# A change to a kernel

A Trainium2 kernel in raw Bass. Each change is traced through the code before it is run; then its result is given, and at the end why.

## The inputs

From the reference program:

~~~python
D_MODEL = 2048
BATCH = 1
SEQ = 256
DEPTH = 2
N_MIXERS = 2
N_HEADS = 16
Q_LORA = 512
KV_LORA = 512
QK_NOPE = 128
QK_ROPE = 64
V_HEAD = 128
QK_HEAD = QK_NOPE + QK_ROPE
ROPE_THETA = 10000.0
Q_BLOCK = 128
POOL_WINDOWS = (2, 4, 8, 16)
N_POOL_GROUPS = len(POOL_WINDOWS)
POOL_GROUP = D_MODEL // N_POOL_GROUPS
D_FF = 4 * D_MODEL
EPS = 1e-6
N_ATTN_LAYERS = (DEPTH + 1) // 2
N_POOL_LAYERS = DEPTH // 2
kernel_name = "hybrid_mla_multiscale_pool_sqrelu"
_drawn_inputs = setup_inputs
def setup_inputs(seed: int = 0) -> dict:
    key = jax.random.key(seed)
    ks = jax.random.split(key, 16)
    f32 = jnp.float32
    def nrm(k, shape, fan_in):
        return jax.random.normal(k, shape, f32) * (fan_in ** -0.5)
    def gain(k, shape):
        return 1.0 + 0.05 * jax.random.normal(k, shape, f32)
    na, nb, nl = N_ATTN_LAYERS, N_POOL_LAYERS, DEPTH
    return {
        "x": jax.random.normal(ks[0], (BATCH, SEQ, D_MODEL), f32),
        "positions": jnp.broadcast_to(jnp.arange(SEQ, dtype=jnp.int32), (BATCH, SEQ)),
        "ln_mix": gain(ks[1], (nl, D_MODEL)),
        "ln_mlp": gain(ks[2], (nl, D_MODEL)),
        "w_dqkv": nrm(ks[3], (na, D_MODEL, Q_LORA + KV_LORA + QK_ROPE), D_MODEL),
        "q_norm": gain(ks[4], (na, Q_LORA)),
        "kv_norm": gain(ks[5], (na, KV_LORA)),
        "w_uq": nrm(ks[6], (na, Q_LORA, N_HEADS * QK_HEAD), Q_LORA),
        "w_ukv": nrm(ks[7], (na, KV_LORA, N_HEADS * (QK_NOPE + V_HEAD)), KV_LORA),
        "w_o": nrm(ks[8], (na, N_HEADS * V_HEAD, D_MODEL), N_HEADS * V_HEAD),
        "w_pool": nrm(ks[9], (nb, N_POOL_GROUPS, POOL_GROUP, POOL_GROUP), POOL_GROUP),
        "pool_scale": gain(ks[10], (nb, D_MODEL)),
        "w_up": nrm(ks[11], (nl, D_MODEL, D_FF), D_MODEL),
        "w_down": nrm(ks[12], (nl, D_FF, D_MODEL), D_FF),
        "final_norm": gain(ks[13], (D_MODEL,)),
    }
def setup_inputs(seed=0):
    import zlib
    import numpy as np
    out = dict(_drawn_inputs(seed))
    spreads = {}
    factors = {'q_norm': 5.788, 'kv_norm': 3.883, 'pool_scale': 5.312}
    for name, (base, spread) in spreads.items():
        noise = np.random.default_rng([zlib.crc32(name.encode()), seed]).standard_normal(out[name].shape)
        drawn = base * np.exp(spread * noise) if base else spread * noise
        out[name] = __import__('jax').numpy.asarray(drawn.astype(out[name].dtype))
    for name, factor in factors.items():
        out[name] = (out[name] * factor).astype(out[name].dtype)
    return out
~~~

## The kernel

This version passes the check below. Parts that the changes do not touch are left out, as marked.

~~~python
import math
from contextlib import ExitStack
import numpy as np
import concourse.bass as bass
from concourse import mybir
F32 = mybir.dt.float32
F32R = mybir.dt.float32r
I32 = mybir.dt.int32
ALU = mybir.AluOpType
ACT = mybir.ActivationFunctionType
P = 128
D_MODEL = 2048
SEQ = 256
NT = SEQ // P
KT = D_MODEL // P
N_HEADS = 16
LORA = 512
LT = LORA // P
NOPE = 128
ROPE = 64
HALF = ROPE // 2
QK_HEAD = NOPE + ROPE
V_HEAD = 128
GH = 4
GROUPS = N_HEADS // GH
# ... lines 26 to 34 left out
SLABS = D_MODEL // COLS
FF_SLABS = D_FF // COLS
FB = COLS // P
U_DQKV = 0
U_ATT = U_DQKV + 2 * KT // 2
U_WO = U_ATT + 8 * GROUPS
U_MLP = (U_WO + SLABS * KT // 2, 0)
# ... lines 42 to 52 left out
GAIN_COL = (0, 2 * KT, KT, 3 * KT)
Q_GAIN = 4 * KT
N_GAINS = 4 * KT + 2 * LT
# ... lines 56 to 61 left out
def trunk(nc, x, positions, ln_mix, ln_mlp, w_dqkv, q_norm, kv_norm, w_uq, w_ukv, w_o,
          w_pool, pool_scale, w_up, w_down, final_norm, shape_consts, band_consts, out):
    ctx = ExitStack()
    with ctx:
        def sb(name, shape, dt=F32):
            return ctx.enter_context(nc.sbuf_tensor(name, shape, dt))
        def sem(name):
            return ctx.enter_context(nc.semaphore(name))
        resid = sb("resid", [P, NT, D_MODEL])
# ... lines 71 to 73 left out
        xt = sb("xt", [P, KT, 2 * SEQ], F32R)
        xt2 = sb("xt2", [P, KT, 2 * SEQ], F32R)
        mid = sb("mid", [P, 2, FB, 2 * SEQ], F32R)
        scratch = sb("scratch", [P, 2 * D_MODEL])
# ... lines 78 to 82 left out
        consts = sb("consts", [P, 3 * P + 1])
        gain_col = sb("gain_col", [P, N_GAINS])
        small = sb("small", [P, 96])
        ps = ctx.enter_context(nc.psum_tensor("ps", [P, 8, COLS], F32))
        ident = consts[:, 0:P]
        causal = consts[:, P:3 * P]
        inv_freq = consts[:, 3 * P:3 * P + 1]
        latent_t = mid[:, :, :, :].rearrange("p a b c -> p (a b) c")
        q_t = xt2[:, 0:4, :]
        k_t = xt2[:, 4:8, :]
        v_hi = xt2[:, 8:10, :]
        v_lo = xt2[:, 10:12, :]
        qr_t = xt2[:, 12:14, :]
        kr_t = xt2[:, 14:16, :]
        turned_into = (xt, xt2, xt, xt2)
        latent = scratch[:, 0:2 * NT * LORA].rearrange("p (t n) -> p t n", t=NT)
        tail_raw = early[:, 0:KT * ROPE].rearrange("p (k c) -> p k c", k=KT)
        tail_hi = q_t[:, 0:2, :].rearrange("p a (k c) -> p (a k) c", c=ROPE)
        tail_lo = q_t[:, 2:4, :].rearrange("p a (k c) -> p (a k) c", c=ROPE)
        k_rope = early[:, KT * ROPE:KT * ROPE + 512].rearrange("p (t a r j) -> p t a r j", t=NT, a=2, r=4)
        pos_i = early[:, 8 * P:8 * P + SEQ].bitcast(I32)
        gain_rows = early[0:N_GAINS, 11 * P:12 * P]
# ... lines 105 to 107 left out
        fold_s = [scratch[:, s * 1024:(s + 1) * 1024].rearrange("p (b n) -> p b n", b=FB) for s in (2, 3)]
        rot_b = scratch[:, 1024:1536].rearrange("p (a n) -> p a n", a=2)
        rot_x = scratch[:, 1536:2048].rearrange("p (a n) -> p a n", a=2)
        rot_c = scratch[:, 3072:3584].rearrange("p (a n) -> p a n", a=2)
        rot_s = scratch[:, 3584:4096].rearrange("p (a n) -> p a n", a=2)
        squares_out = scratch[:, 1024:2048].rearrange("p (t n) -> p t n", t=NT)
        pool_gained = scratch[:, 0:1024].rearrange("p (t n) -> p t n", t=NT)
        pool_sums = [scratch[:, s * 1024:(s + 1) * 1024].rearrange("p (t n) -> p t n", t=NT) for s in (2, 3)]
        result = scratch[:, :].rearrange("p (t n) -> p t n", t=NT)
        sumsq = small[:, 0:8].rearrange("p (t s) -> p t s", t=NT)
# ... lines 118 to 132 left out
        consts_in, gains_in, pos_in, tail_in = sem("consts_in"), sem("gains_in"), sem("pos_in"), sem("tail_in")
# ... lines 134 to 136 left out
        gains_turned, gains_ready, eps_set = sem("gains_turned"), sem("gains_ready"), sem("eps_set")
# ... lines 138 to 147 left out
        c_scaled, c_turned, ct_hi_made, ct_made = sem("c_scaled"), sem("c_turned"), sem("ct_hi_made"), sem("ct_made")
        kr_copied, kr_turned = sem("kr_copied"), sem("kr_turned")
        table_step, angles_made, tables_made = sem("table_step"), sem("angles_made"), sem("tables_made")
        rot_low, rot_step, rot_made, rot_hi, rotated = (sem("rot_low"), sem("rot_step"), sem("rot_made"),
                                                        sem("rot_hi"), sem("rotated"))
        r_summed = sem("r_summed")
        q_low, q_summed, q_hi, q_made = sem("q_low"), sem("q_summed"), sem("q_hi"), sem("q_made")
        k_low, k_summed, k_hi, k_made = sem("k_low"), sem("k_summed"), sem("k_hi"), sem("k_made")
# ... lines 156 to 159 left out
        o_done, o_low, o_summed, o_hi, o_made = (sem("o_done"), sem("o_low"), sem("o_summed"),
# ... lines 161 to 163 left out
        @block.sync
        def _(sp):
            def load(c, source, dyn=0, width=COLS):
                if c >= RAW_SLOTS:
                    sp.wait_ge(lo_made, 2 * (c - RAW_SLOTS) + 2 + dyn)
# ... lines 169 to 180 stand in the diff
                         .rearrange("(k p) n -> p k n", p=P)).then_inc(tail_in, 16)
            uq = rows(w_uq[0], 0).rearrange("p k (h c) -> p k h c", h=N_HEADS)
            ukv = rows(w_ukv[0], 0).rearrange("p k (h c) -> p k h c", h=N_HEADS)
            def load_heads(c, w, h0, c0, width, dyn, h_dyn):
                if c >= RAW_SLOTS:
                    sp.wait_ge(lo_made, 2 * (c - RAW_SLOTS) + 2 + dyn)
                for k in range(LT):
                    dst = weight_raw[:, c % RAW_SLOTS, k, 0:GH * width].rearrange("p (h c) -> p h c", h=GH)
                    sp.dma_start(dst, w[:, k, bass.ds(h_dyn + h0, GH), c0:c0 + width]).then_inc(
# ... lines 190 to 195 left out
            with sp.Fori(0, GROUPS) as g:
                load_group(U_ATT // 2, g * 8, g * GH)
            for slab in range(SLABS):
                for c in range(4):
                    load(U_WO // 2 + 4 * slab + c, rows(w_o[0], 4 * P * c)[:, :, slab * COLS:(slab + 1) * COLS])
# ... lines 201 to 208 left out
            def load_mlp(layer):
                c = U_MLP[layer] // 2
                load_up(layer, c, 0)
                with sp.Fori(0, FF_SLABS // 2 - 1) as i:
# ... lines 213 to 221 left out
            for g in range(SLABS):
                load(U_POOL // 2 + g, rows(w_pool[0, g], 0))
            load_mlp(1)
            for half in range(2):
                cols = slice(half * D_MODEL // 2, (half + 1) * D_MODEL // 2)
                for t, made in enumerate((final_t0, final_t1)):
                    sp.wait_ge(made, half + 1)
                    sp.dma_start(out[0, t * P:(t + 1) * P, cols], result[:, t, cols]).then_inc(out_done, 16)
            sp.wait_ge(out_done, 16 * 2 * NT)
        @block.gpsimd
        def _(pool):
            pool.dma_start(pos_i, positions.to_broadcast([P, SEQ])).then_inc(pos_in, 16)
            pool.dma_start(row_gain[:, :], pool_scale.to_broadcast([P, D_MODEL])).then_inc(scale_in, 16)
            pool.wait_ge(probs_turned, GROUPS)
# ... lines 236 to 240 left out
            for s in range(SLABS - 1):
                pool.wait_ge(squared, NT * (4 * SLABS + s + 1))
                for t in range(NT):
# ... lines 244 to 248 left out
        def raw_ready(v):
            c = v // 2
            per = lambda j: 16 * LT if U_ATT // 2 <= j < U_WO // 2 else 16
# ... lines 252 to 256 left out
        def is_rope(v):
            return U_ATT <= v < U_WO and (v - U_ATT) % 8 in (4, 5)
        @block.scalar
        def _(act):
# ... lines 261 to 272 left out
            def position(k, dyn=0, raw_dyn=0):
                split(k + LEAD, dyn, raw_dyn)
            def squares(n, s):
# ... lines 276 to 279 left out
                if n + s > 0:
                    act.wait_ge(squared, NT * (SLABS * n + s))
                if n > 0 and s == 0:
                    act.wait_ge(totalled, n)
                for t in range(NT):
# ... lines 285 to 288 left out
                nc.scalar.activation(root, total, ACT.Sqrt, bias=eps, scale=1.0 / D_MODEL).then_inc(rooted, 1)
            def turn_hi(n, s):
                for k in range(4 * s, 4 * s + 4):
                    act.wait_ge(turned, 8 * n + k // 2 + 1)
                    bank = TURN_BANK[n][s] + k // 2 % 2
# ... lines 294 to 300 stand in the diff
                                         scale=rstd[:, t:t + 1], accum_out=c_sumsq[:, j, t:t + 1]).then_inc(c_squared, 1)
                act.wait_ge(c_squared, 2 * j + 2)
                nc.scalar.activation(c_root[:, j, :], c_sumsq[:, j, :], ACT.Sqrt, bias=eps,
                                     scale=1.0 / LORA).then_inc(c_rooted, 1)
                act.wait_ge(c_scale_made, j + 1)
# ... lines 306 to 316 stand in the diff
                nc.scalar.copy(fold_b[side], ps[:, 4 * side:4 * side + 4, SEQ:2 * SEQ]).then_inc(low, 1)
# ... lines 318 to 328 stand in the diff
            for s in range(SLABS):
# ... lines 330 to 336 stand in the diff
            for k in range(U_DQKV + 4, U_ATT):
                position(k)
                if k == 5:
                    act.wait_ge(tail_in, 16)
                    nc.scalar.copy(tail_hi, tail_raw).then_inc(tail_hi_made, 1)
                if k == 6:
                    act.wait_ge(angles_made, 1)
                    for a in range(2):
                        nc.scalar.activation(sin_t[:, a, :], rot_c[:, 0, :], ACT.Sin).then_inc(tables_made, 1)
# ... lines 346 to 353 stand in the diff
                    last = nc.scalar.activation(k_rope[:, t, :, r, :],
# ... lines 355 to 370 stand in the diff
                nc.scalar.copy(v_hi[:, :, :], ps[:, 6:8, :]).then_inc(v_hi_made, 1)
            def exps(g, dyn=0):
                act.wait_ge(neg_max_made, g + 1 + dyn)
                for h in range(GH):
                    for t in range(NT):
                        i = NT * h + t
                        part = probs[:, h, SCORE_COLS[t][0]:SCORE_COLS[t][1]]
                        nc.scalar.activation(part, part, ACT.Exp, bias=neg_max[:, i:i + 1], scale=SCALE,
                                             accum_out=row_sum[:, i:i + 1]).then_inc(exp_made, 1)
            def pt_round(g, dyn=0):
# ... lines 381 to 423 stand in the diff
                    squares(1, (k - U_WO) // 8 - 1)
                    turn_hi(1, (k - U_WO) // 8 - 1)
            def mlp(layer, norm_index):
                s0 = layer * FF_SLABS
                def up(b, s, dyn=0, raw_dyn=0):
                    side = 0 if s == 0 else 1
                    for k in range(8):
                        position(b + k, dyn, raw_dyn)
# ... lines 432 to 436 left out
                def square_hi(s, s_dyn=0):
                    round_hi(s0 + s, s_dyn, up_squared, mid[:, s % 2, :, 0:SEQ], fold_s[1], up_hi)
                def down(b, s_up, dyn=0, raw_dyn=0, s_dyn=0):
                    for k in range(8):
                        position(b + k, dyn, raw_dyn)
# ... lines 442 to 462 left out
            for k in range(U_POOL, U_MLP[1]):
                position(k)
# ... lines 465 to 479 left out
            act.wait_ge(gained, NT * SLABS)
            for half in range(2):
                cols = slice(half * D_MODEL // 2, (half + 1) * D_MODEL // 2)
                nc.scalar.activation(result[:, 0, cols], resid[:, 0, cols], ACT.Copy,
                                     scale=rstd[:, 0:1]).then_inc(final_t0, 1)
        @block.vector
        def _(dve):
            def as_f32(a):
                return a.bitcast(F32)
            def split(v, dyn=0):
# ... lines 490 to 492 left out
                if is_rope(v):
                    for (dst, src), (hi, _) in zip(rope_views(weight_lo, v, raw_of(v)),
                                                   rope_views(weight_hi, v, raw_of(v))):
                        last = nc.vector.tensor_tensor(dst, src, as_f32(hi), ALU.subtract)
                else:
                    last = nc.vector.tensor_tensor(weight_lo[:, v % LEAD, :, :], raw_of(v),
                                                   as_f32(weight_hi[:, v % LEAD, :, :]), ALU.subtract)
                last.then_inc(lo_made, 1)
            def position(k, dyn=0):
                split(k + LEAD, dyn)
            def mean_square(n):
                dve.wait_ge(squared, NT * SLABS * (n + 1))
# ... lines 505 to 516 left out
            def turn_lo(n, s):
                for k in range(4 * s, 4 * s + 4):
                    dve.wait_ge(xt_hi_made, KT * n + k // 2 * 2 + 2)
# ... lines 520 to 525 left out
            def c_norm(j):
                dve.wait_ge(c_rooted, j + 1)
                nc.vector.reciprocal(c_rstd[:, j, :], c_root[:, j, :]).then_inc(c_rstd_made, 1)
                dve.wait_ge(c_rstd_made, j + 1)
                nc.vector.tensor_tensor(c_scale[:, j, :], c_rstd[:, j, :], rstd, ALU.mult).then_inc(c_scale_made, 1)
                for k in range(LT):
                    dve.wait_ge(ct_hi_made, LT * j + k // 2 * 2 + 2)
# ... lines 533 to 539 stand in the diff
                steps = [0]
                def then_wait(instruction):
                    steps[0] += 1
                    instruction.then_inc(table_step, 1)
                    dve.wait_ge(table_step, steps[0])
                angle, turns, r = rot_s[:, 0, :], rot_s[:, 1, :], rot_c[:, 0, :]
                shifted, wrap = rot_c[:, 1, :], rot_s[:, 0, :]
                dve.wait_ge(pos_in, 16)
                dve.wait_ge(consts_in, 16)
# ... lines 549 to 553 left out
                                                         op0=ALU.mult, op1=ALU.add))
                for part in (TWO_PI_B, TWO_PI_C):
                    then_wait(nc.vector.scalar_tensor_tensor(out=r, in0=turns, scalar=-part, in1=r,
                                                             op0=ALU.mult, op1=ALU.add))
                then_wait(nc.vector.tensor_scalar(shifted, r, 0.5 * math.pi, None, ALU.add))
                then_wait(nc.vector.tensor_scalar(wrap, shifted, math.pi, -2.0 * math.pi, ALU.is_gt, ALU.mult))
# ... lines 560 to 565 stand in the diff
                nc.vector.tensor_tensor(rot_x[:, 0, :], rot_c[:, 0, :], rot_s[:, 1, :], ALU.subtract)
                nc.vector.tensor_tensor(rot_x[:, 1, :], rot_c[:, 1, :], rot_s[:, 0, :],
                                        ALU.add).then_inc(rot_made, 1)
                dve.wait_ge(rot_hi, n + 1 + dyn)
                nc.vector.tensor_tensor(dst[:, :, SEQ:2 * SEQ], rot_x, as_f32(dst[:, :, 0:SEQ]),
                                        ALU.subtract).then_inc(rotated, 1)
            def fold_sum(n, dyn, low, summed, side):
                dve.wait_ge(low, n + 1 + dyn)
                nc.vector.tensor_tensor(fold_s[side], ps[:, 4 * side:4 * side + 4, 0:SEQ], fold_b[side],
                                        ALU.add).then_inc(summed, 1)
            def subtract_hi(n, dyn, value, dst, hi, made):
# ... lines 577 to 593 stand in the diff
                                        ALU.subtract).then_inc(v_made, 1)
            def mask_scores(g, dyn=0):
                for h in range(GH):
                    if h % 2 == 0:
                        dve.wait_ge(scores_done, 2 * g + h // 2 + 1 + dyn * 2)
                        nc.vector.memset(step_mark[:, h // 2:h // 2 + 1], 0.0)
                    for t in range(NT):
                        lo, hi = SCORE_COLS[t]
                        i = NT * h + t
                        nc.vector.tensor_tensor_reduce(
                            out=probs[:, h, lo:hi], in0=ps[:, 4 + h, lo:hi], in1=causal[:, (1 - t) * P:2 * P],
                            scale=1.0, scalar=-3.4e38, op0=ALU.add, op1=ALU.max,
                            accum_out=row_max[:, i:i + 1]).then_inc(scores_masked, 1)
                dve.wait_ge(scores_masked, 8 * (g + 1) + dyn * 8)
                nc.vector.tensor_scalar(neg_max, row_max, -SCALE, None, ALU.mult).then_inc(neg_max_made, 1)
            def normalise(g, dyn=0):
                dve.wait_ge(exp_made, 8 * (g + 1) + dyn * 8)
                nc.vector.reciprocal(inv_sum, row_sum).then_inc(inv_made, 1)
                dve.wait_ge(inv_made, g + 1 + dyn)
                for h in range(GH):
                    for t in range(NT):
                        i = NT * h + t
                        part = probs[:, h, SCORE_COLS[t][0]:SCORE_COLS[t][1]]
                        nc.vector.tensor_scalar(part, part, inv_sum[:, i:i + 1], None, ALU.mult).then_inc(probs_made, 1)
            def pt_low(g, dyn=0):
                dve.wait_ge(pt_hi_made, 2 * (g + 1) + dyn * 2)
                nc.vector.tensor_tensor(p_t[:, :, 2 * P:4 * P], ps[:, 0:4, 0:2 * P], as_f32(p_t[:, :, 0:2 * P]),
# ... lines 621 to 650 stand in the diff
                    dve.wait_ge(slab_read, s + s_dyn)
                for t in range(NT):
                    cols = resid[:, t, n * COLS:(n + 1) * COLS]
                    sums = ps[:, bank + 2 * (n % 2) + t, :]
                    if scale is None:
                        last = nc.vector.tensor_tensor(cols, sums, cols, ALU.add)
                    else:
                        last = nc.vector.scalar_tensor_tensor(out=cols, in0=sums, scalar=scale[:, t:t + 1],
# ... lines 659 to 661 left out
            for s in range(SLABS):
                if s == 0:
                    dve.wait_ge(gains_ready, 1)
# ... lines 665 to 668 left out
            for k in range(U_DQKV + 4, U_ATT):
                position(k)
# ... lines 671 to 673 left out
                    dve.wait_ge(tail_hi_made, 1)
                    nc.vector.tensor_tensor(tail_lo, tail_raw, as_f32(tail_hi), ALU.subtract).then_inc(tail_made, 1)
                if k == 7:
                    dve.wait_ge(rstd_made, 1)
                    c_norm(0)
# ... lines 679 to 701 stand in the diff
                add_slab(U_WO + 8 * n + 7, S_WO + n, n, 4)
                if n >= 1:
                    turn_lo(1, n - 1)
            def mlp(layer, norm_index):
                s0 = layer * FF_SLABS
                def up(b, s, dyn=0, s_dyn=0):
                    side = 0 if s == 0 else 1
                    for k in range(8):
                        position(b + k, dyn)
# ... lines 711 to 714 left out
                    nc.vector.tensor_tensor(fold_s[0], ps[:, 4 * side:4 * side + 4, 0:SEQ], fold_b[0],
                                            ALU.add).then_inc(up_summed, 1)
                def square(s, s_dyn=0):
                    dve.wait_ge(up_summed, s0 + s + 1 + s_dyn)
                    nc.vector.scalar_tensor_tensor(out=fold_s[1], in0=fold_s[0], scalar=0.0, in1=fold_s[0],
                                                   op0=ALU.max, op1=ALU.mult).then_inc(up_squared, 1)
                def square_low(s, s_dyn=0):
                    subtract_hi(s0 + s, s_dyn, fold_s[1], mid[:, s % 2, :, :], up_hi, up_made)
                def down(b, s, s_up, dyn=0, s_dyn=0):
                    for k in range(8):
                        position(b + k, dyn)
# ... lines 726 to 747 left out
            def add_pooled(g):
# ... lines 749 to 751 left out
                for t in range(NT):
                    nc.vector.tensor_tensor(pool_gained[:, t, :], ps[:, 4 + 2 * (g % 2) + t, :],
                                            row_gain[:, g * COLS:(g + 1) * COLS], ALU.mult).then_inc(pool_scaled, 1)
                dve.wait_ge(pool_scaled, NT * (g + 1))
# ... lines 756 to 765 left out
            for k in range(U_POOL, U_MLP[1]):
                position(k)
# ... lines 768 to 776 left out
            dve.wait_ge(squared, NT * SLABS * 5)
# ... lines 778 to 780 left out
            for t in range(NT):
# ... lines 782 to 784 left out
            dve.wait_ge(gained, NT * SLABS)
# ... lines 786 to 790 left out
        def _(pe):
            mm = nc.tensor.matmul
            def token_unit(k, source, tile, bank, first, last, dyn=0):
                pe.wait_ge(lo_made, k + 1 + dyn)
                s = k % LEAD
                for j in range(2):
                    for t in range(NT):
# ... lines 798 to 800 left out
                        mm(o, hi, weight_hi[:, s, j, :], start=first and j == 0, stop=False)
                        mm(o, hi, weight_lo[:, s, j, :], start=False, stop=False)
                        end = mm(o, lo, weight_hi[:, s, j, :], start=False, stop=last and j == 1)
                end.then_inc(unit_used, 1)
            def weight_unit(k, source, tile, bank, first, last, dyn=0, blocks=FB):
                pe.wait_ge(lo_made, k + 1 + dyn)
                s = k % LEAD
                for j in range(2):
                    for f in range(blocks):
                        w_hi = weight_hi[:, s, j, f * P:(f + 1) * P]
                        w_lo = weight_lo[:, s, j, f * P:(f + 1) * P]
                        both = (w_hi, source[:, tile + j, :], ps[:, bank + f, :])
                        high = (w_lo, source[:, tile + j, 0:SEQ], ps[:, bank + f, 0:SEQ])
                        order = (high, both) if j == 1 else (both, high)
                        for i, (w, m, o) in enumerate(order):
                            end = mm(o, w, m, start=first and j == 0 and i == 0, stop=last and j == 1 and i == 1)
                end.then_inc(unit_used, 1)
            def turn(n, s):
                if n == 0:
                    pe.wait_ge(x_in[s], 16)
                else:
                    pe.wait_ge(slab_read, ADDED_BEFORE[n] + s + 1)
                if s == 2:
                    xt_ready(n, 3)
                if n == 2 and s == 3:
                    xt_ready(n, 7)
                for b in range(2):
                    for a in range(2):
                        f = s * COLS + (2 * b + a) * P
                        for t in range(NT):
                            end = nc.tensor.transpose(
                                ps[:, TURN_BANK[n][s] + b, a * SEQ + t * P:a * SEQ + (t + 1) * P],
                                resid[:, t, f:f + P], ident)
                    end.then_inc(turned, 1)
            def xt_ready(n, k):
                pe.wait_ge(xt_made, KT * n + k + 1)
            def c_turn(j):
                pe.wait_ge(c_scaled, NT * (j + 1))
                for b in range(2):
# ... lines 840 to 863 stand in the diff
                    hi, lo = xt[:, k, t * P:(t + 1) * P], xt[:, k, SEQ + t * P:SEQ + (t + 1) * P]
                    o = ps[:, 4 + t, 0:ROPE]
                    mm(o, hi, tail_hi[:, k, :], start=k == 0, stop=False)
# ... lines 867 to 883 stand in the diff
                    weight_unit(b + u, latent_t, LT + 2 * u, 4, u == 0, u == 1, i * 8)
            def project_rope(g, i=0):
                pe.wait_ge(k_summed, g + 1 + i)
                b = U_ATT + 8 * g + 4
                for u in range(2):
                    weight_unit(b + u, latent_t, 2 * u, 4, u == 0, u == 1, i * 8, blocks=2)
            def project_v(g, i=0):
                b = U_ATT + 8 * g + 6
                for u in range(2):
                    token_unit(b + u, latent_t, LT + 2 * u, 6, u == 0, u == 1, i * 8)
            def scores(g, i=0):
                pe.wait_ge(q_made, g + 1 + i)
                pe.wait_ge(k_made, g + 1 + i)
                pe.wait_ge(rotated, g + 2 + i)
                for h in range(GH):
                    if h == 2:
                        pe.wait_ge(v_made, g + 1 + i)
                    for t in range(NT):
                        lo, hi = SCORE_COLS[t]
                        o, keys = ps[:, 4 + h, lo:hi], (t + 1) * P
                        def three(rows, q, k, start, stop):
                            q_hi, q_lo = q[rows, t * P:(t + 1) * P], q[rows, SEQ + t * P:SEQ + (t + 1) * P]
                            k_hi, k_lo = k[rows, 0:keys], k[rows, SEQ:SEQ + keys]
                            mm(o, q_hi, k_hi, start=start, stop=False)
                            mm(o, q_hi, k_lo, start=False, stop=False)
                            return mm(o, q_lo, k_hi, start=False, stop=stop)
                        three(slice(0, P), q_t[:, h, :], k_t[:, h, :], True, False)
                        rows = slice(h * HALF, (h + 1) * HALF)
                        three(rows, qr_t[:, 0, :], kr_t[:, 0, :], False, False)
                        end = three(rows, qr_t[:, 1, :], kr_t[:, 1, :], False, True)
                    if h % 2 == 1:
                        end.then_inc(scores_done, 1)
            def turn_probs(g, i=0):
                pe.wait_ge(probs_made, 8 * (g + 1) + i * 8)
                pe.wait_ge(q_summed, min(g + 2, GROUPS) + i)
                for h in range(GH):
                    for c in (0, P, 2 * P):
                        end = nc.tensor.transpose(ps[:, h, c:c + P], probs[:, h, c:c + P], ident)
                end.then_inc(probs_turned, 1)
            def values(g, i=0):
                pe.wait_ge(pt_made, 2 * (g + 1) + i * 2)
                pe.wait_ge(v_made, g + 1 + i)
                for h in range(GH):
# ... lines 927 to 931 left out
                    end = mm(halves[:, :, P:2 * P], v_hi[:, 1, c],
                             p_t[:, h, 4 * P:6 * P].rearrange("p (a n) -> p a n", a=2), start=False, stop=True)
                end.then_inc(o_done, 1)
            def attention_step(g, i=0):
                scores(g, i)
                if g > 0:
                    pe.wait_ge(o_summed, g + i)
                project_q(g + 1, i)
                pe.wait_ge(scores_masked, 8 * (g + 1) + i * 8)
                project_k(g + 1, i)
                turn_probs(g, i)
                project_rope(g + 1, i)
# ... lines 944 to 950 stand in the diff
            project_v(0)
            attention_step(0)
            with pe.Fori(0, GROUPS - 2) as i:
                attention_step(1, i)
            scores(GROUPS - 1)
            turn_probs(GROUPS - 1)
            values(GROUPS - 1)
            pe.wait_ge(o_made, GROUPS)
            for n in range(SLABS):
# ... lines 960 to 963 left out
                if n >= 1:
                    turn(1, n - 1)
            def mlp(layer, norm_index):
                s0 = layer * FF_SLABS
                def up(b, s, dyn=0, s_dyn=0):
                    if s >= 2:
                        pe.wait_ge(up_summed, s0 + s + s_dyn)
                    for u in range(8):
                        if s == 0:
                            xt_ready(norm_index, max(2 * u + 1, 11))
                        weight_unit(b + u, xt2, 2 * u, 0 if s == 0 else 4, u == 0, u == 7, dyn)
                        if s == 0 and u == 1:
                            turn(norm_index, SLABS - 1)
                def down(b, s, dyn=0, s_dyn=0, closing=False):
                    pe.wait_ge(up_made, s0 + s + 1 + s_dyn)
                    for n in range(SLABS):
# ... lines 980 to 983 left out
                        if closing and n >= 1:
                            turn(2, n - 1)
# ... lines 986 to 1001 left out
            def pool_products(g):
                xt_ready(2, LT * g + LT - 1)
# ... lines 1004 to 1007 left out
                for u in range(2):
                    token_unit(U_POOL + 2 * g + u, xt, LT * g + 2 * u, 2 * (g % 2), u == 0, u == 1)
            def pool_windows(g):
                pe.wait_ge(pool_copied, g + 1)
                if g == 0:
                    pe.wait_ge(bands_scaled, NT)
                    xt_ready(2, KT - 1)
# ... lines 1015 to 1023 left out
            turn(2, SLABS - 1)
# ... lines 1025 to 1029 left out
            turn(3, 0)
            pool_windows(2)
            pe.wait_ge(pool_copied, 4)
            turn(3, 1)
            pool_windows(3)
            turn(3, 2)
            mlp(1, 3)
_INS = ["x", "positions", "ln_mix", "ln_mlp", "w_dqkv", "q_norm", "kv_norm", "w_uq", "w_ukv", "w_o",
        "w_pool", "pool_scale", "w_up", "w_down", "final_norm"]
def shape_constants():
# ... lines 1040 to 1043 left out
    first = np.concatenate([np.eye(P, dtype=np.float32), causal, np.tile(inv_freq, P // HALF)[:, None]], axis=1)
# ... lines 1045 to 1050 left out
    return np.ascontiguousarray(first), np.ascontiguousarray(second)
def kernel(**inputs):
# ... lines 1053 to 1056 left out
    consts, bands = shape_constants()
    given = [(name, np.ascontiguousarray(inputs[name])) for name in _INS]
    for name, a in given + [("shape_consts", consts), ("band_consts", bands)]:
        arrays[f"in_{name}"] = a
        args.append(nc.dram_tensor(f"in_{name}", a.shape, mybir.dt.from_np(a.dtype), kind="ExternalInput").ap())
# ... lines 1062 to 1065 left out
~~~

## The check

Each version is built for the chip and then run in the instruction-level simulator with its race detector on. The run must end, and the outputs must be finite and agree with the reference within bounds. A version can fail by a data race, a semaphore race, a deadlock, NaN or inf, wrong values, a read of memory that it has not written, or a refusal by the build. The simulator fills memory that was never written with NaN and refuses most reads of bytes that still belong to an earlier tile.

## Change 1, to the kernel above

~~~diff
--- before.py
+++ after.py
@@ -169,12 +169,20 @@
                 sp.dma_start(weight_raw[:, c % RAW_SLOTS, :, 0:width], source).then_inc(raw_in[c % RAW_SLOTS], 16)
             def rows(w, first, n=4):
                 return w[first:first + n * P, :].rearrange("(k p) n -> p k n", p=P)
+            sp.dma_start(consts[:, :], shape_consts).then_inc(consts_in, 16)
             for slab in range(2):
                 for c in range(4):
                     if slab == 0:
                         cols = slice(c * COLS, (c + 1) * COLS)
                         sp.dma_start(resid[:, :, cols], x[0].rearrange("(t p) n -> p t n", p=P)[:, :, cols]
                                      ).then_inc(x_in[c], 16)
+                    if slab == 0 and c == 0:
+                        first = 0
+                        for g in (ln_mix, ln_mlp, q_norm, kv_norm):
+                            n = g.shape[0] * g.shape[1] // P
+                            sp.dma_start(gain_rows[first:first + n, :],
+                                         g.rearrange("l (k p) -> (l k) p", p=P)).then_inc(gains_in, 16)
+                            first += n
                     load(U_DQKV // 2 + 4 * slab + c,
                          rows(w_dqkv[0], 4 * P * c)[:, :, slab * COLS:(slab + 1) * COLS])
             sp.dma_start(tail_raw, w_dqkv[0, :, 2 * LORA:2 * LORA + ROPE]
@@ -294,7 +302,7 @@
                     g = GAIN_COL[n] + k
                     nc.scalar.activation(turned_into[n][:, k, 0:SEQ], ps[:, bank, (k % 2) * SEQ:(k % 2 + 1) * SEQ],
                                          ACT.Copy, scale=gain_col[:, g:g + 1]).then_inc(xt_hi_made, 1)
-            def c_norm(j):
+            def c_norm_start(j):
                 act.wait_ge(unit_used, U_DQKV + 8 * (j + 1))
                 for t in range(NT):
                     nc.scalar.activation(latent[:, t, j * LORA:(j + 1) * LORA], ps[:, 4 + 2 * j + t, :], ACT.Square,
@@ -306,11 +314,12 @@
                 for t in range(NT):
                     nc.scalar.activation(latent[:, t, j * LORA:(j + 1) * LORA], ps[:, 4 + 2 * j + t, :], ACT.Copy,
                                          scale=c_scale[:, j, t:t + 1]).then_inc(c_scaled, 1)
+            def c_round(j):
                 for k in range(LT):
                     act.wait_ge(c_turned, 2 * j + k // 2 + 1)
                     g = Q_GAIN + j * LT + k
                     nc.scalar.activation(latent_t[:, j * LT + k, 0:SEQ],
-                                         ps[:, 2 * j + k // 2, (k % 2) * SEQ:(k % 2 + 1) * SEQ], ACT.Copy,
+                                         ps[:, 6 * j + k // 2, (k % 2) * SEQ:(k % 2 + 1) * SEQ], ACT.Copy,
                                          scale=gain_col[:, g:g + 1]).then_inc(ct_hi_made, 1)
             def fold_low(k, dyn, low, side):
                 act.wait_ge(unit_used, k + 1 + dyn)
@@ -318,11 +327,6 @@
             def round_hi(n, dyn, value_made, dst, value, hi):
                 act.wait_ge(value_made, n + 1 + dyn)
                 nc.scalar.copy(dst, value).then_inc(hi, 1)
-            act.dma_start(consts[:, :], shape_consts).then_inc(consts_in, 16)
-            for n, (g, rows) in enumerate(((ln_mix, 2 * KT), (ln_mlp, 2 * KT), (q_norm, LT), (kv_norm, LT))):
-                first = (0, 2 * KT, 4 * KT, 4 * KT + LT)[n]
-                act.dma_start(gain_rows[first:first + rows, :],
-                              g.rearrange("l (k p) -> (l k) p", p=P)).then_inc(gains_in, 16)
             act.wait_ge(gains_turned, 1)
             nc.scalar.copy(gain_col[:, :], ps[:, 7, 0:N_GAINS]).then_inc(gains_ready, 1)
             act.wait_ge(gains_ready, 1)
@@ -330,7 +334,6 @@
                 turn_hi(0, s)
                 split(2 * s)
                 split(2 * s + 1)
-            for s in range(SLABS):
                 squares(0, s)
             act.wait_ge(eps_set, 1)
             root_of_mean(0, 0)
@@ -346,8 +349,9 @@
                         nc.scalar.activation(cos_t[:, a, :], rot_c[:, 1, :], ACT.Sin).then_inc(tables_made, 1)
                 if k == 7:
                     act.wait_ge(rstd_made, 1)
-                    c_norm(0)
-            c_norm(1)
+                    c_norm_start(0)
+                    c_round(0)
+            c_norm_start(1)
             act.wait_ge(tail_done, 1)
             for t in range(NT):
                 for r in range(4):
@@ -355,16 +359,20 @@
                                                 ps[:, 4 + t, 0:ROPE].rearrange("p (a j) -> p a j", a=2),
                                                 ACT.Copy, scale=rstd[:, t:t + 1])
             last.then_inc(kr_copied, 1)
+            c_round(1)
             round_hi(0, 0, rot_made, kr_t[:, :, 0:SEQ], rot_x, rot_hi)
-            def q_fold(g, dyn=0):
+            def q_low_part(g, dyn=0):
                 fold_low(U_ATT + 8 * g + 1, dyn * 8, q_low, 0)
+            def q_round(g, dyn=0):
                 round_hi(g, dyn, q_summed, q_t[:, :, 0:SEQ], fold_s[0], q_hi)
-            def k_fold(g, dyn=0):
+            def k_low_part(g, dyn=0):
                 fold_low(U_ATT + 8 * g + 3, dyn * 8, k_low, 1)
+            def k_round(g, dyn=0):
                 round_hi(g, dyn, k_summed, k_t[:, :, 0:SEQ], fold_s[1], k_hi)
-            def r_fold(g, dyn=0):
+            def r_low_part(g, dyn=0):
                 act.wait_ge(unit_used, U_ATT + 8 * g + 6 + dyn * 8)
                 nc.scalar.copy(rot_b, ps[:, 4:6, SEQ:2 * SEQ]).then_inc(rot_low, 1)
+            def r_round(g, dyn=0):
                 round_hi(g + 1, dyn, rot_made, qr_t[:, :, 0:SEQ], rot_x, rot_hi)
             def v_round(g, dyn=0):
                 act.wait_ge(unit_used, U_ATT + 8 * g + 8 + dyn * 8)
@@ -381,43 +389,45 @@
                 act.wait_ge(probs_turned, g + 1 + dyn)
                 nc.scalar.copy(p_t[:, :, 0:2 * P], ps[:, 0:4, 0:2 * P]).then_inc(pt_hi_made, 1)
                 nc.scalar.copy(p_t[:, :, 4 * P:5 * P], ps[:, 0:4, 2 * P:3 * P]).then_inc(pt_hi_made, 1)
-            def o_fold(g, dyn=0):
+            def o_low_part(g, dyn=0):
                 act.wait_ge(o_done, g + 1 + dyn)
                 nc.scalar.copy(fold_b[0], ps[:, 0:4, SEQ:2 * SEQ]).then_inc(o_low, 1)
+            def o_round(g, dyn=0):
                 act.wait_ge(o_summed, g + 1 + dyn)
                 nc.scalar.copy(xt[:, bass.ds(dyn * GH + g * GH, GH), 0:SEQ], fold_s[0]).then_inc(o_hi, 1)
             def attention_step(g, i=0):
                 b, dyn, raw_dyn = U_ATT + 8 * (g + 1), i * 8, i * 16 * LT
-                exps(g, i)
+                if g >= 0:
+                    exps(g, i)
                 position(b, dyn, raw_dyn)
+                q_low_part(g + 1, i)
                 position(b + 1, dyn, raw_dyn)
-                q_fold(g + 1, i)
+                q_round(g + 1, i)
                 position(b + 2, dyn, raw_dyn)
+                k_low_part(g + 1, i)
                 position(b + 3, dyn, raw_dyn)
-                k_fold(g + 1, i)
-                pt_round(g, i)
+                k_round(g + 1, i)
+                if g >= 0:
+                    pt_round(g, i)
                 position(b + 4, dyn, raw_dyn)
+                r_low_part(g + 1, i)
                 position(b + 5, dyn, raw_dyn)
-                r_fold(g + 1, i)
-                o_fold(g, i)
+                r_round(g + 1, i)
+                if g >= 0:
+                    o_low_part(g, i)
                 position(b + 6, dyn, raw_dyn)
+                if g >= 0:
+                    o_round(g, i)
+                v_round(g + 1, i)
                 position(b + 7, dyn, raw_dyn)
-                v_round(g + 1, i)
-            for k in range(U_ATT, U_ATT + 8):
-                position(k)
-                if k == U_ATT + 1:
-                    q_fold(0)
-                if k == U_ATT + 3:
-                    k_fold(0)
-                if k == U_ATT + 5:
-                    r_fold(0)
-            v_round(0)
+            attention_step(-1)
+            attention_step(0)
             with act.Fori(0, GROUPS - 2) as i:
-                attention_step(0, i)
-            attention_step(GROUPS - 2)
+                attention_step(1, i)
             exps(GROUPS - 1)
             pt_round(GROUPS - 1)
-            o_fold(GROUPS - 1)
+            o_low_part(GROUPS - 1)
+            o_round(GROUPS - 1)
             for k in range(U_WO, U_MLP[0]):
                 position(k)
                 if (k - U_WO) % 8 == 7 and k - U_WO > 7:
@@ -533,7 +543,7 @@
                     g = Q_GAIN + j * LT + k
                     nc.vector.scalar_tensor_tensor(
                         out=latent_t[:, j * LT + k, SEQ:2 * SEQ],
-                        in0=ps[:, 2 * j + k // 2, (k % 2) * SEQ:(k % 2 + 1) * SEQ],
+                        in0=ps[:, 6 * j + k // 2, (k % 2) * SEQ:(k % 2 + 1) * SEQ],
                         scalar=gain_col[:, g:g + 1], in1=as_f32(latent_t[:, j * LT + k, 0:SEQ]),
                         op0=ALU.mult, op1=ALU.subtract).then_inc(ct_made, 1)
             def rope_angles():
@@ -560,6 +570,8 @@
                 then_wait(nc.vector.tensor_tensor(shifted, shifted, wrap, ALU.add))
                 nc.vector.tensor_scalar(rot_c, rot_c, PI_IN, -PI_IN, ALU.min, ALU.max).then_inc(angles_made, 1)
             def rotate(n, source, dst, dyn=0):
+                if isinstance(n, int) and n >= 1:
+                    dve.wait_ge(rot_made, n + dyn)
                 nc.vector.tensor_tensor(rot_c, source, cos_t[:, :, :], ALU.mult).then_inc(rot_step, 1)
                 nc.vector.tensor_tensor(rot_s, source, sin_t[:, :, :], ALU.mult).then_inc(rot_step, 1)
                 dve.wait_ge(rot_step, 2 * n + 2 + 2 * dyn)
@@ -577,17 +589,10 @@
                 dve.wait_ge(hi, n + 1 + dyn)
                 nc.vector.tensor_tensor(dst[:, :, SEQ:2 * SEQ], value, as_f32(dst[:, :, 0:SEQ]),
                                         ALU.subtract).then_inc(made, 1)
-            def q_fold(g, dyn=0):
-                fold_sum(g, dyn, q_low, q_summed, 0)
-                subtract_hi(g, dyn, fold_s[0], q_t, q_hi, q_made)
-            def k_fold(g, dyn=0):
-                fold_sum(g, dyn, k_low, k_summed, 1)
-                subtract_hi(g, dyn, fold_s[1], k_t, k_hi, k_made)
-            def r_fold(g, dyn=0):
+            def r_sum(g, dyn=0):
                 dve.wait_ge(rot_low, g + 1 + dyn)
                 nc.vector.tensor_tensor(rot_x, ps[:, 4:6, 0:SEQ], rot_b, ALU.add).then_inc(r_summed, 1)
                 dve.wait_ge(r_summed, g + 1 + dyn)
-                rotate(g + 1, rot_x, qr_t, dyn)
             def v_low(g, dyn=0):
                 dve.wait_ge(v_hi_made, g + 1 + dyn)
                 nc.vector.tensor_tensor(v_lo[:, :, :], ps[:, 6:8, :], as_f32(v_hi[:, :, :]),
@@ -621,30 +626,38 @@
                                         ALU.subtract).then_inc(pt_made, 1)
                 nc.vector.tensor_tensor(p_t[:, :, 5 * P:6 * P], ps[:, 0:4, 2 * P:3 * P],
                                         as_f32(p_t[:, :, 4 * P:5 * P]), ALU.subtract).then_inc(pt_made, 1)
-            def o_fold(g, dyn=0):
-                fold_sum(g, dyn, o_low, o_summed, 0)
+            def o_low_part(g, dyn=0):
                 dve.wait_ge(o_hi, g + 1 + dyn)
                 heads = xt[:, bass.ds(dyn * GH + g * GH, GH), :]
                 nc.vector.tensor_tensor(heads[:, :, SEQ:2 * SEQ], fold_s[0], as_f32(heads[:, :, 0:SEQ]),
                                         ALU.subtract).then_inc(o_made, 1)
             def attention_step(g, i=0):
                 b, dyn = U_ATT + 8 * (g + 1), i * 8
-                mask_scores(g, i)
+                if g >= 0:
+                    mask_scores(g, i)
                 position(b, dyn)
+                fold_sum(g + 1, i, q_low, q_summed, 0)
+                if g >= 0:
+                    normalise(g, i)
                 position(b + 1, dyn)
-                q_fold(g + 1, i)
-                normalise(g, i)
+                subtract_hi(g + 1, i, fold_s[0], q_t, q_hi, q_made)
                 position(b + 2, dyn)
+                fold_sum(g + 1, i, k_low, k_summed, 1)
                 position(b + 3, dyn)
-                k_fold(g + 1, i)
-                pt_low(g, i)
+                subtract_hi(g + 1, i, fold_s[1], k_t, k_hi, k_made)
+                if g >= 0:
+                    pt_low(g, i)
                 position(b + 4, dyn)
+                r_sum(g + 1, i)
                 position(b + 5, dyn)
-                r_fold(g + 1, i)
-                o_fold(g, i)
+                rotate(g + 1, rot_x, qr_t, i)
+                if g >= 0:
+                    fold_sum(g, i, o_low, o_summed, 0)
                 position(b + 6, dyn)
+                if g >= 0:
+                    o_low_part(g, i)
+                v_low(g + 1, i)
                 position(b + 7, dyn)
-                v_low(g + 1, i)
             def add_slab(k, s, n, bank, scale=None, dyn=0, s_dyn=0):
                 dve.wait_ge(unit_used, k + 1 + dyn)
                 if s >= 1:
@@ -679,23 +692,16 @@
             c_norm(1)
             dve.wait_ge(kr_turned, 1)
             dve.wait_ge(tables_made, 4)
-            rotate(0, ps[:, 6, :].rearrange("p (a n) -> p a n", a=2), kr_t)
-            for k in range(U_ATT, U_ATT + 8):
-                position(k)
-                if k == U_ATT + 1:
-                    q_fold(0)
-                if k == U_ATT + 3:
-                    k_fold(0)
-                if k == U_ATT + 5:
-                    r_fold(0)
-            v_low(0)
+            rotate(0, ps[:, 4, :].rearrange("p (a n) -> p a n", a=2), kr_t)
+            attention_step(-1)
+            attention_step(0)
             with dve.Fori(0, GROUPS - 2) as i:
-                attention_step(0, i)
-            attention_step(GROUPS - 2)
+                attention_step(1, i)
             mask_scores(GROUPS - 1)
             normalise(GROUPS - 1)
             pt_low(GROUPS - 1)
-            o_fold(GROUPS - 1)
+            fold_sum(GROUPS - 1, 0, o_low, o_summed, 0)
+            o_low_part(GROUPS - 1)
             for n in range(SLABS):
                 for k in range(8):
                     position(U_WO + 8 * n + k)
@@ -840,24 +846,27 @@
                     for a in range(2):
                         for t in range(NT):
                             f = j * LORA + (2 * b + a) * P
-                            end = nc.tensor.transpose(ps[:, 2 * j + b, a * SEQ + t * P:a * SEQ + (t + 1) * P],
+                            end = nc.tensor.transpose(ps[:, 6 * j + b, a * SEQ + t * P:a * SEQ + (t + 1) * P],
                                                       latent[:, t, f:f + P], ident)
                     end.then_inc(c_turned, 1)
             pe.wait_ge(consts_in, 16)
+            turn(0, 0)
             pe.wait_ge(gains_in, 64)
             nc.tensor.transpose(ps[:, 7, 0:N_GAINS], gain_rows, ident[0:N_GAINS, 0:N_GAINS]).then_inc(gains_turned, 1)
-            turn(0, 0)
             for slab in range(2):
                 for u in range(8):
                     if slab == 0:
-                        if u % 2 == 0 and u < 6:
-                            if u == 4:
-                                pe.wait_ge(gains_ready, 1)
-                            turn(0, u // 2 + 1)
+                        if u in (0, 1, 3):
+                            turn(0, (u + 3) // 2)
                         xt_ready(0, 2 * u + 1)
                     token_unit(U_DQKV + 8 * slab + u, xt, 2 * u, 4 + 2 * slab, u == 0, u == 7)
                     if slab == 1 and u == 1:
                         c_turn(0)
+            def project_q(g, i=0):
+                b = U_ATT + 8 * g
+                for u in range(2):
+                    weight_unit(b + u, latent_t, 2 * u, 0, u == 0, u == 1, i * 8)
+            pe.wait_ge(c_scaled, NT)
             pe.wait_ge(tail_made, 1)
             for t in range(NT):
                 for k in range(KT):
@@ -867,17 +876,15 @@
                     mm(o, hi, tail_lo[:, k, :], start=False, stop=False)
                     end = mm(o, lo, tail_hi[:, k, :], start=False, stop=k == KT - 1)
             end.then_inc(tail_done, 1)
+            pe.wait_ge(ct_made, LT)
+            project_q(0)
             c_turn(1)
             pe.wait_ge(kr_copied, 1)
             for a in range(2):
                 for t in range(NT):
-                    end = nc.tensor.transpose(ps[:, 6, a * SEQ + t * P:a * SEQ + (t + 1) * P],
+                    end = nc.tensor.transpose(ps[:, 4, a * SEQ + t * P:a * SEQ + (t + 1) * P],
                                               k_rope[:, t, a, :, :].rearrange("p r j -> p (r j)"), ident)
             end.then_inc(kr_turned, 1)
-            def project_q(g, i=0):
-                b = U_ATT + 8 * g
-                for u in range(2):
-                    weight_unit(b + u, latent_t, 2 * u, 0, u == 0, u == 1, i * 8)
             def project_k(g, i=0):
                 b = U_ATT + 8 * g + 2
                 for u in range(2):
@@ -944,7 +951,6 @@
                 values(g, i)
                 project_v(g + 1, i)
             pe.wait_ge(ct_made, 2 * LT)
-            project_q(0)
             pe.wait_ge(rot_step, 2)
             project_k(0)
             project_rope(0)
~~~

### Trace

1. Inventory of the hunks.
 - SP: issues `consts` (`consts_in`) first, then the four `gain_rows` loads (`gains_in`) after the x slab 0 load. ACT loses those DMAs.
 - ACT: `c_norm` splits into `c_norm_start` and `c_round`. Latent turn banks change from 2j to 6j. `squares(0, s)` joins the first loop. Fold helpers split into low part and round. `attention_step(-1)`, `(0)` and a loop of `(1, i)` replace the unrolled first group, the loop of `(0, i)` and static `(GROUPS - 2)`.
 - DVE: bank 6j, a `rot_made` wait in `rotate`, split fold helpers, `kr_turned` source bank 4, the same regrouping of steps.
 - PE: `turn(0,0)` before the gains transpose, turns at u = 0, 1, 3, `gains_ready` wait gone, `c_scaled` and `ct_made` waits added, `project_q(0)` earlier, k-rope turn in bank 4.

2. Gains on SP. `n` is 2*2048/128 = 32, 32, then 512/128 = 4, 4, so `first` is 0, 32, 64, 68, the old rows. Four DMAs give 64, matching `pe.wait_ge(gains_in, 64)`. All are issued before any load that could wait on `lo_made`, so no cycle starts here.

3. Start of PE. Turns: u=0 gives s=1, u=1 gives s=2, u=3 gives s=3. Does the removed `gains_ready` wait expose bank 7? By u=1, `xt_ready(0, 1)` has passed; `xt_made` follows `xt_hi_made`, and ACT issues those after `act.wait_ge(gains_ready, 1)`. So bank 7 has been read. `turn(0,3)` now follows `xt_made` ≥ 6 rather than 8. Its bank is in `TURN_BANK`, whose values are left out; the removed wait points at banks 6 and 7, but that cannot be confirmed.

4. Latent banks. Slab 1 sums in banks 6, 7; ACT's `c_norm_start(1)` reads them and raises `c_scaled` to 4, and `c_turn(1)` waits for `NT * (j + 1)` = 4 before writing 6, 7. Readers on ACT and DVE both use `6 * j`. The tail writes banks 4, 5, read by slab 0's normalisation; `pe.wait_ge(c_scaled, NT)` orders that. `project_q(0)` writes banks 0 to 3 after `ct_made` ≥ 4, so banks 0, 1 have been read by both engines.

5. Bank 4 for the key rope. The transposes follow `kr_copied`, after ACT's copies out of 4, 5. DVE reads bank 4 after `kr_turned`; PE waits `rot_step` ≥ 2 and `ct_made` ≥ 8 before `project_k(0)` overwrites 4 to 7. Closed at those waits.

6. Does splitting `c_norm(1)` make a cycle? ACT raises `c_scaled`, then waits `tail_done`; PE's tail needs only `c_scaled` 2 and `tail_made`. PE's `c_turn(1)` needs 4, already raised. Then `c_round(1)` gets `c_turned` 3 and 4. DVE's `ct_hi_made` waits follow. No cycle.

7. Fold buffers. DVE's `fold_sum` for q writes `fold_s[0]` after its own `o_low_part`, which waited `o_hi`, so ACT has read the old value. `rotate` writes `rot_c` and `rot_s` over `fold_s[1]` after `subtract_hi` waited `k_hi`. The result in `rot_x` is read by ACT under `rot_made` and by DVE under `rot_hi`. The definition of `fold_b` is left out.

8. Counts in the regrouped steps. Bodies are g = -1, 0, then 1 with i = 0, 1, so groups 0 to 3 are folded. `exps(1, i)` waits `neg_max_made` 2 + i, correct. `lo_made` and `unit_used` move by 8 per trip, correct.

9. Which splits does the loop body make? The first ACT loop splits 0 to 7, and the next starts with `position(4)`, which is `split(4 + LEAD)`; continuity gives LEAD = 4. U_ATT = 16 and U_WO = 16 + 32 = 48. With g = 1, b = 16 + 16 = 32, so the static splits are 36 to 43. Trip i = 0 makes 36 to 43; trip i = 1 makes 44 to 51. Units 48 to 51 belong to W_O.

10. Do W_O units have the loop's raw increment? The step passes `raw_dyn = i * 16 * LT` = 64 for i = 1. `per` gives 64 for chunks 8 to 23 and 16 otherwise. A group has four chunks, and one slot gains 64 per group, which fits RAW_SLOTS = 4 (the constant itself is left out; with two slots the gain would be 128, not the passing code's 64).

11. Slot 0 by hand. Chunks 0 and 4 give 32. Chunks 8, 12, 16, 20 give 256, total 288. Chunk 24, W_O's first, uses one `load` DMA of 16, total 304. ACT at `position(b + 4, dyn, raw_dyn)` has static v = 40, chunk 20, count 288; plus 64 it is 352. The real unit is 48, and its data are present at 304.

12. Can another load raise slot 0 to 352? The next is chunk 28, for which SP waits `lo_made` ≥ 2*(28 - 4) + 2 = 50. That needs units 48 and 49 split on DVE, which follow ACT's hi split of 48. ACT is stopped before it. SP waits on DVE, DVE on ACT, ACT on a semaphore held at 304.

13. Does the removed form explain this? Its loop of `attention_step(0, i)` had b = 24 and static splits 28 to 35, reaching 43 at i = 1, all attention units. The static `attention_step(GROUPS - 2)` had b = 40, splits 44 to 51, with `raw_dyn` 0, so W_O counts came from `raw_ready` itself. That static last step is what the change drops. The exact `raw_ready` body is left out, but its `per` function makes the mixed increments plain.

14. DVE and PE in the same trip. DVE's split has no raw argument, and `is_rope` is false for both 40 to 43 and 48 to 51, so no other mismatch appears. PE already ran `(1, i)` with `lo_made` alone.

15. Weighing. The wait for 352 against a ceiling of 304 holds on every schedule. The unseen bank of `turn(0,3)` is only a possibility and does not outweigh it. The forecast is a hang in the second trip of the ACT attention loop.

Verdict before the run: it deadlocks (chance of passing: 5 in 100).

### Result

The version failed with a data race.

~~~text
RaceCondition: Single-core race (core 0)
READ(scratch) without proper synchronization with prior op WRITE(scratch) which is DVE instruction #82, but this READ is only synchronized with DVE instructions through #80.
Prior Instruction I-2037 : DVE TensorTensor out=[dt.float32@scratch_set+3072:[[4096, 128], [1, 512]]] in=[dt.float32@scratch_set+1536:[[4096, 128], [1, 512]], dt.float32@cos_t_set:[[512, 128], [1, 512]]] op=AluOpType.mult  update:S[rot_step]++1
Current Instruction I-2040 : DVE TensorTensor wait:S[rot_step]>=2 out=[dt.float32@scratch_set+1536:[[4096, 128], [1, 256]]] in=[dt.float32@scratch_set+3072:[[4096, 128], [1, 256]], dt.float32@scratch_set+3840:[[4096, 128], [1, 256]]] op=AluOpType.subtract 
~~~

## Trying a fix

I-2040 waits `rot_step` >= 2 but reads `rot_c` at scratch+3072, which I-2037 (DVE #82) writes; synchronization reaches only #80. I-2037 reads `rot_x` at +1536, so this is the first query rotation, not the key one. The old `r_fold(0)` called `rotate(1, ...)`. The new `attention_step(-1)` calls `rotate(g + 1, rot_x, qr_t, i)`, hence n = 0, and the key rotation already raised the count to 2. The query needs 4, and later groups are one short too. `rotate(g + 2, ...)` supplies it, also aligning the `rot_made` and `rot_hi` waits. Separately, steps 9 to 13 hold: ACT's second loop trip would wait for 352 where W_O gives 304. Looping over group 0 plus a static last step keeps those counts exact.

~~~diff
--- before.py
+++ after.py
@@ -422,7 +422,7 @@
                 position(b + 7, dyn, raw_dyn)
             attention_step(-1)
-            attention_step(0)
             with act.Fori(0, GROUPS - 2) as i:
-                attention_step(1, i)
+                attention_step(0, i)
+            attention_step(GROUPS - 2)
             exps(GROUPS - 1)
             pt_round(GROUPS - 1)
@@ -651,5 +651,5 @@
                 r_sum(g + 1, i)
                 position(b + 5, dyn)
-                rotate(g + 1, rot_x, qr_t, i)
+                rotate(g + 2, rot_x, qr_t, i)
                 if g >= 0:
                     fold_sum(g, i, o_low, o_summed, 0)
~~~

Query rotations now wait for `rot_step` 4, 6, 8 and 10, and `rot_hi` 2 to 5, matching `r_round`. ACT's loop covers splits 28 to 43, all attention units; the static step covers 44 to 51 with `raw_dyn` 0, so the W_O wait is 304. Group order still matches DVE and PE. The remaining risk is a hidden race around `fold_b`, whose definition is left out, or the earlier `turn(0, 3)`; the printed waits appear to cover both. Chance of passing: 85 in 100.

The patched version passed the check.

The run confirms that the two edits together pass the check; the patched version was not run on a chip. `rotate(g + 2, rot_x, qr_t, i)` cures the race and keeps the regrouping. "one short too" is loose for `rot_step`: those waits were two increments short. The ACT loop edit was never tested alone, and its 352 and 304 rest on left-out lines. Running `attention_step(0)` statically, then a loop of `GROUPS - 3`, would also leave the last step static.

## Why change 1 failed

The rule behind the message is that a DVE read of an earlier DVE write needs a wait covering that write or an explicit drain between the two. Before the change, the helper's group index was already one above the step's, so its argument counted the key rotation.

For the second, unrun fault, the rule is that a loop's fixed increment must give, on each trip, a count that covers the load the trip needs and that the semaphore can still reach. The last trip crosses from four loads a chunk to one.

The fault would likely give wrong values on the chip (not run). For the reported pair, the VectorE page of the Trainium skill says the DRAIN does not make same-engine reads safe, but that one intervening op removed the staleness, and the `rot_s` multiply intervenes. I-2040 also reads the tail of `rot_s`, which that multiply has just written, with no op between them, so that read can be stale. The same n, however, makes `dve.wait_ge(rot_hi, n + 1 + dyn)` ask for 1, met by the key's rounding, so DVE can read `qr_t` before ACT writes its high part.

The trace in hindsight. Step 8 left the fault out: under "Counts in the regrouped steps" it checked `exps`, `lo_made` and `unit_used`, rightly, but never the n given to `rotate`. Step 7 is false. It closed `rot_x` with "by DVE under `rot_hi`" without a value; 1 was already reached.

Steps 9 to 13 forecast a hang in the second trip of `attention_step(1, i)` on ACT. The sums recount, with LEAD and the slot count inferred, and the hang is likely, but no run showed it; the race came in group 0, earlier. The patched version does not have that trip: its last step is static with `raw_dyn` 0. Its pass does not prove the hang, since both edits went in together. Step 15's ranking failed because the earlier fault was unseen.

To carry over. When a helper is split and its callers' group index shifts, substitute the first group into every count argument, and compare each wait with the value that the previous call on the same semaphore already left.
